# A change to a kernel

A Trainium2 kernel in raw Bass. Each change is traced through the code before it is run; then its result is given, and at the end why.

## The inputs

From the reference program:

~~~python
D_MODEL = 1024
BATCH = 1
SEQ = 512
DEPTH = 2
DEC_BATCH = 8
DEC_SEQ = 8
PAST_LEN = 1024
PAGE_SIZE = 128
HEAD_DIM = 64
N_A_LAYERS = DEPTH // 2
N_B_LAYERS = DEPTH - N_A_LAYERS
MIX_WIDTH = 3 * D_MODEL // 4
RWKV_HEADS = MIX_WIDTH // HEAD_DIM
MEM_HEADS = 4
MEM_WIDTH = MEM_HEADS * HEAD_DIM
MEM_TOKENS = 256
DIL_GROUPS = ((128, 1), (512, 4), (2048, 16))
N_GROUPS = len(DIL_GROUPS)
GROUP_HEADS = MIX_WIDTH // (N_GROUPS * HEAD_DIM)
DIL_WIDTH = GROUP_HEADS * HEAD_DIM
D_FF = -(-8 * D_MODEL // (3 * 256)) * 256
LORA_W = 64
LORA_A = 64
LORA_V = 32
LORA_G = 128
ROPE_THETA = 10000.0
NORM_EPS = 1e-6
LNX_EPS = HEAD_DIM * 1e-5
Q_BLOCK = 128
kernel_name = 'rwkv7_dilated_yoco_decoder'
~~~

The reference program's inputs, by name, type and shape:

~~~text
x_prompt: float32 [1, 512, 1024]
x_sample: float32 [8, 8, 1024]
state_wkv: float32 [1, 8, 12, 64, 64]
state_shift: float32 [1, 8, 1024]
cache_win_g0: float32 [8, 128, 2, 4, 64]
cache_win_g1: float32 [8, 512, 2, 4, 64]
cache_win_g2: float32 [8, 1024, 2, 4, 64]
cache_mem: float32 [2, 8, 256, 2, 4, 64]
mem_prompt: float32 [1, 256, 1024]
g_pre_mix: float32 [2, 1024]
g_post_mix: float32 [2, 1024]
g_pre_ffn: float32 [2, 1024]
g_post_ffn: float32 [2, 1024]
g_mem: float32 [2, 1024]
w_mem_kv: float32 [2, 1024, 512]
w_ffn_in: float32 [2, 1024, 5632]
w_ffn_out: float32 [2, 2816, 1024]
a_mu: float32 [1, 6, 1024]
a_w_in: float32 [1, 1024, 2560]
a_w0: float32 [1, 768]
a_w1: float32 [1, 1024, 64]
a_w2: float32 [1, 64, 768]
a_a0: float32 [1, 768]
a_a1: float32 [1, 1024, 64]
a_a2: float32 [1, 64, 768]
a_v0: float32 [0, 768]
a_v1: float32 [0, 1024, 32]
a_v2: float32 [0, 32, 768]
a_g1: float32 [1, 1024, 128]
a_g2: float32 [1, 128, 768]
a_k_k: float32 [1, 768]
a_k_a: float32 [1, 768]
a_r_k: float32 [1, 12, 64]
a_lnx_w: float32 [1, 768]
a_lnx_b: float32 [1, 768]
a_w_out: float32 [1, 1024, 1024]
g_kv: float32 [1024]
w_kv: float32 [1024, 1536]
b_w_in: float32 [1, 1024, 1024]
b_w_out: float32 [1, 512, 1024]
~~~

## The kernel

This version passes the check below. Parts that the changes do not touch are left out, as marked.

~~~python
import math
from contextlib import ExitStack
import concourse.bass as bass
from concourse import mybir
ALU = mybir.AluOpType
ACT = mybir.ActivationFunctionType
F32 = mybir.dt.float32
F32R = mybir.dt.float32r
AX_X = mybir.AxisListType.X
P = 128
D = 1024
KD = D // P
TP, NB, TS = 512, 8, 8
NS = NB * TS
T = TP + NS
HALF = T // 2
HD = 64
MIX = 3 * D // 4
CM = MIX // P
FF = 2816
KF = FF // P
C = 64
NCH = T // C
SAMPLE = NCH - 1
LEVELS = 6
SAMPLE_LEVELS = 3
MEMT = 256
SCALE = HD ** -0.5
NEG = -1e30
MU, G_PRE, G_POST, G_PRE_F, G_POST_F, G_MEM, G_KV, SHIFT = 0, 6, 8, 10, 12, 14, 16, 17
W0, A0, K_K, K_A, R_K, LNX_W, LNX_B = 25, 26, 27, 28, 29, 30, 31
NVEC, NVEC_D = 32, 25
# ... lines 33 to 39 stand in the diff
NCONST = _at
KEYS_S = 512 + 512 + 128 + 3 * NS
KEYS_P = TP + 2 * P
SLOT = CM * T
A_R, A_K, A_V, A_A, A_LW = [i * SLOT for i in range(5)]
A_CUM, A_TMP = A_R, A_V
BIG = KD * T
A_XD, A_XN, A_X1, A_X2 = [5 * SLOT + i * BIG for i in range(4)]
A_H0 = A_X2
A_WK = A_XD
A_G, A_CL = A_XN, A_XN + SLOT
A_BON = A_CL + 6912
A_KK = A_X2 + BIG
# ... lines 53 to 55 left out
A_FH, A_FL = 0, HF * T
A_XH = 2 * HF * T
# ... lines 58 to 69 left out
ARENA = A_RSTD + 2 * T
WCOL = 2048
RING = 3
def trunk(nc, I, O):
    units = []
    split_at = []
    tiles = 0
    def rows(w):
        return w.rearrange("(k p) n -> p k n", p=P)
    def add(src, nk, n, done, parts=P, split=False):
# ... lines 80 to 84 left out
    def add_cols(w, c0, n, nk, step=256, split=False):
        for c in range(c0, c0 + n, step):
            add(rows(w)[:, :, c:c + step], nk, step, step // P, split=split)
# ... lines 88 to 91 left out
    add(rows(I["a_w1"][0]), KD, 64, 1)
    END_W1 = tiles
    add(rows(I["a_a1"][0]), KD, 64, 1)
    END_A1 = tiles
    add(I["a_w2"][0].unsqueeze(1), 1, MIX, CM, 64)
    END_W = tiles
    add(I["a_a2"][0].unsqueeze(1), 1, MIX, CM, 64)
    END_A = tiles
    for u in range(CM // 2):
        add(rows(w_in)[:, :, MIX + u * 256:MIX + (u + 1) * 256], KD, 256, 2 if u == 0 else 4)
# ... lines 102 to 109 left out
    add(rows(I["a_g1"][0]), KD, 128, 1)
# ... lines 111 to 143 left out
    with ExitStack() as ctx:
        def sb(name, shape, dtype=F32):
            return ctx.enter_context(nc.sbuf_tensor(name, shape, dtype))
        def sem(name):
            return ctx.enter_context(nc.semaphore(name))
        banks = ctx.enter_context(nc.psum_tensor("banks", [P, 8, 512], F32))
# ... lines 150 to 163 left out
        qmem = sb("qmem", [P, 2, T])
        decay_end = sb("decay_end", [P, CM, 16])
        state = sb("state", [P, 2, CM, HD])
# ... lines 167 to 170 left out
        def const(name):
            a, b = CONSTS[name]
            return consts[:, a:b]
        def at(off, *dims, parts=P):
            n = 1
            for d in dims:
                n *= d
            v = arena[0:parts, off:off + n]
            names = [f"d{i}" for i in range(len(dims))]
            if len(dims) == 1:
                return v
            sizes = {k: d for k, d in zip(names, dims)}
            return v.rearrange(f"p ({' '.join(names)}) -> p {' '.join(names)}", **sizes)
        ident = const("ident")
        o_centred = consts[:, CONSTS["carry"][0]:CONSTS["carry"][0] + CM * C].rearrange("p (c v) -> p c v", c=CM)
# ... lines 186 to 195 left out
        h0 = at(A_H0, KD, T)
        xn = at(A_XN, KD, T)
        xd = at(A_XD, KD, T)
        xmix = [at(A_X1, KD, T), at(A_X2, KD, T)]
        sq0 = at(A_XD, KD, T)
        lora_mid = [arena[:, A_RSTD + i * T:A_RSTD + (i + 1) * T] for i in range(2)]
        ln_ms = arena[:, A_RSTD:A_RSTD + T]
        rstd = arena[:, A_RSTD + T:A_RSTD + 2 * T]
        R, K, V, A, LW, KK, BON, CUM, TMP, G = [at(o, CM, T) for o in (A_R, A_K, A_V, A_A, A_LW, A_KK, A_BON, A_CUM, A_TMP, A_G)]
        h = at(A_H, KD, T)
        sq_y, sq_h, sq_f = at(A_SQY, KD, T), at(A_SQH, KD, T), at(A_XH, KD, T)
        y = at(A_Y, KD, T)
        cat = at(A_CAT, KD, T)
        x_parts = [at_r(o, KD, T) for o in (A_XH, A_XL)]
        f_parts = [at_r(o, HF, T) for o in (A_FH, A_FL)]
        w_parts = [[at_r(A_WS + (2 * i + j) * WCOL, WCOL) for j in range(2)] for i in range(2)]
        gate = qmem
        def flat(v):
            return v.rearrange("p a b -> p (a b)")
        zero_rows = at(16640, 512)
        def wk(i, off=A_WK):
            return at(off + i * CM * C, CM, C)
        xt_all = [at(A_LW + j * CM * C, CM, C) for j in range(NCH)]
        inv_bufs = [[wk(4 * i + n) for n in range(4)] for i in range(2)]
# ... lines 220 to 226 stand in the diff
        order = [SAMPLE] + list(range(SAMPLE))
        groups = [(0, 1), (2, 3), (4, 5), (6, 7), (SAMPLE,)]
        def levels(j):
            return SAMPLE_LEVELS if j == SAMPLE else LEVELS
        def cols(j):
            return slice(j * C, (j + 1) * C)
        def hp(i):
            return slice(HD * i, HD * i + HD)
        def over(v, n):
            return v.unsqueeze(1).broadcast_to([v.shape[0], n, v.shape[1]])
        def each(v, n):
            return v.unsqueeze(2).broadcast_to([v.shape[0], v.shape[1], n])
# ... lines 239 to 243 left out
        PAIRS = NB // 2
# ... lines 245 to 248 left out
        W_D = TP + 2 * P
        att = [{}, {}]
        for l in range(2):
            a, o = att[l], ATT[l]
            a["cat"] = at(o["cat"], KD if l == 0 else 4, T)
# ... lines 254 to 256 left out
            a["qs"] = [at(o["qs"] + i * 512, NB, 2, 4 * TS) for i in range(1 if l == 0 else 4)]
            a["kt"] = [at(o["kt"] + i * 512, 2, MEMT) for i in range(4)]
            a["kv"] = [at(o["v"][i], 2, 512) for i in range(4)]
        kc, qc, vc = at(A_KC, CM, T), at(A_QC, CM, T), at(A_VC, CM, T)
        rot = [at(A_ROTK, CM, T), at(A_ROTQ, CM, T)]
        cos_sin = at(A_COS, 2, T)
# ... lines 263 to 322 left out
        zeroed = sem("zeroed")
        ident_in, consts_in, vrows_in, x_in, xs_in, mem_in = [sem(n) for n in (
            "ident_in", "consts_in", "vrows_in", "x_in", "xs_in", "mem_in")]
        weights_in = [sem(f"weights_in{i}") for i in range(RING)]
        tile_ready, tile_free = sem("tile_ready"), sem("tile_free")
        vec_t, vec_ready = sem("vec_t"), sem("vec_ready")
        xt_ready, xt_free = sem("xt_ready"), sem("xt_free")
        eps_set, mt_ready, mt_free, mem_g_ready = [sem(n) for n in (
            "eps_set", "mt_ready", "mt_free", "mem_g_ready")]
        sq_ready, ms_ready, rstd_ready = [sem(n) for n in ("sq_ready", "ms_ready", "rstd_ready")]
        xn_ready, xlast_ready, xlast_t, shift_ready = [sem(n) for n in (
            "xn_ready", "xlast_ready", "xlast_t", "shift_ready")]
        mix_ready = sem("mix_ready")
        vchain, achain = sem("vector_chain"), sem("scalar_chain")
        h_ready, h_saved, h_back = sem("h_ready"), sem("h_saved"), sem("h_back")
        w_hi, w_lo, x_hi, x_lo = [sem(n) for n in ("w_hi", "w_lo", "x_hi", "x_lo")]
        y_scaled, state_stored, states_stored = sem("y_scaled"), sem("state_stored"), sem("states_stored")
        kv_saved, kv_back, phase_a_stored = sem("kv_saved"), sem("kv_back"), sem("phase_a_stored")
        out_done, slid_done = sem("out_done"), sem("slid_done")
        mkt_t, mkt_ready = sem("mkt_t"), sem("mkt_ready")
        cat_ready = sem("cat_ready")
        gate_ready, f_ready = sem("gate_ready"), sem("f_ready")
        kk_ready, kk_sq, ss_clamped, kk_scale, rk_ready = [sem(n) for n in (
            "kk_ready", "kk_sq", "ss_clamped", "kk_scale", "rk_ready")]
        grown, shrunk, factors_ready = [sem(n) for n in ("grown", "shrunk", "factors_ready")]
        kk_scaled, kk_decayed, k_shrunk, shifted = [sem(n) for n in ("kk_scaled", "kk_decayed", "k_shrunk", "shifted")]
# ... lines 349 to 355 stand in the diff
            "u_psum", "u_sb", "sa_psum", "sa_sb", "o_psum", "o_sb", "ds_psum", "s_new", "on_ready")]
        dsm_psum, dsm_free, s0_scaled = sem("dsm_psum"), sem("dsm_free"), sem("s0_scaled")
        var_ready, gn_ready = sem("var_ready"), sem("gn_ready")
        st_t, st_out = sem("st_t"), sem("st_out")
        sm_s, sm_max, sm_exp, sm_p, sm_t, sm_pt = [sem(n) for n in (
            "sm_s", "sm_max", "sm_exp", "sm_p", "sm_t", "sm_pt")]
        qs_ready = sem("qs_ready")
        keys_in = [sem(f"keys_in{i}") for i in range(3)]
        vals_in = [sem(f"vals_in{i}") for i in range(4)]
        rows_in = [sem(f"rows_in{i}") for i in range(2)]
        cos_in, masks_in, rotated, v_copied = [sem(n) for n in ("cos_in", "masks_in", "rotated", "v_copied")]
        kv_stored = sem("kv_stored")
        block = ctx.enter_context(nc.Block())
        @block.sync
        def _(sp):
# ... lines 371 to 373 left out
            for src, r, n in ((I["a_mu"][0], MU, 6), (I["g_pre_mix"], G_PRE, 2), (I["g_post_mix"], G_POST, 2),
                              (I["g_pre_ffn"], G_PRE_F, 2), (I["g_post_ffn"], G_POST_F, 2), (I["g_mem"], G_MEM, 2),
                              (I["g_kv"].unsqueeze(0), G_KV, 1), (I["state_shift"][0], SHIFT, NB)):
# ... lines 377 to 390 left out
            def window_rows(b, kv, dst, landed_in):
                sp.dma_start(dst[0], I["cache_win_g1"][b, :, kv].rearrange("(m p) h d -> p m (h d)", p=P)).then_inc(landed_in, 16)
                for m in range(4):
                    rows16 = I["cache_win_g2"][b, m * 256:(m + 1) * 256, kv].rearrange("(j r) h d -> j r (h d)", r=16)
                    sp.dma_start(dst[1][:, m, :], rows16[:, 0:TS, :]).then_inc(landed_in, 16)
                sp.dma_start(dst[2], I["cache_win_g0"][b, :, kv].rearrange("p h d -> p (h d)")).then_inc(landed_in, 16)
# ... lines 397 to 465 left out
            def slid_rows(g, b, r0, r1):
                sp.dma_start(O[10 + g][b, r0:r1].rearrange("l k h d -> l (k h d)"),
                             I[f"cache_win_g{g}"][b, r0 + TS:r1 + TS].rearrange("l k h d -> l (k h d)")).then_inc(slid_done, 16)
            for n, (src, nk, w, _, parts) in enumerate(units):
# ... lines 470 to 478 left out
                dst = ring[0:parts, n % RING, 0:nk * w].rearrange("p (k n) -> p k n", k=nk)
                if len(src.shape) == 4:
                    for i in range(2):
                        sp.dma_start(dst[:, :, i * P:(i + 1) * P], src[:, :, i, :]).then_inc(weights_in[n % RING], 16)
                else:
                    sp.dma_start(dst, src).then_inc(weights_in[n % RING], 16)
        @block.gpsimd
        def _(pool):
            stores = [0]
            def store(dst, src):
                stores[0] += 1
                pool.dma_start(dst, src).then_inc(out_done, 16)
# ... lines 491 to 493 left out
            pool.dma_start(O[6][0, 0:TP].rearrange("(p r) k h d -> p (r k h d)", p=P).rearrange("p (n z) -> p n z", z=512),
                           over(zero_rows, 4)).then_inc(phase_a_stored, 16)
# ... lines 496 to 510 left out
            pool.dma_start(O[2][0, 0].rearrange("(c h) v k -> (h v) c k", h=2), prep[0][0]).then_inc(state_stored, 16)
# ... lines 512 to 514 left out
            def store_kv(dst, src):
                pool.dma_start(dst, src).then_inc(kv_stored, 16)
# ... lines 517 to 531 left out
        def _(pe):
            mm = nc.tensor.matmul
# ... lines 534 to 659 left out
            for i, end in enumerate((END_W1, END_A1)):
                w = take()
                pe.wait_ge(tile_free, end)
                for c in range(CM):
                    project(w, c * P, P, lora_mid[i].unsqueeze(1), 1, 64)
            def key_sums(c):
                pe.wait_ge(kk_sq, c + 1)
                project(const("pair").unsqueeze(1), 0, P, TMP[:, c:c + 1, :], 1)
# ... lines 668 to 682 left out
            for c in range(CM):
                project(const("pair").unsqueeze(1), 0, P, BON[:, c:c + 1, :], 1)
            w = take()
            pe.wait_ge(tile_free, END_G1)
            for c in range(CM):
                project(w, c * P, P, lora_mid[0].unsqueeze(1), 1)
            def pairs(bank, lhs, rhs):
                for c in range(CM):
                    for i in range(2):
                        last = mm(banks[hp(i), bank, c * C:(c + 1) * C], lhs(c, i), rhs(c, i), start=True, stop=True)
                return last
            def turned_head(bank, c0, src, i):
                return mm(banks[hp(i), bank, c0:c0 + HD], src, ident[hp(i), hp(i)], start=True, stop=True)
            def turned_pairs(bank, src):
                for c in range(CM):
                    for i in range(2):
                        last = turned_head(bank, c * C, src(c, i), i)
# ... lines 700 to 704 left out
            for grp in groups:
                for i, j in enumerate(grp):
                    pairs(4 * i, lambda c, q: KK[hp(q), c, cols(j)], lambda c, q: A[hp(q), c, cols(j)])
                    pairs(4 * i + 1, lambda c, q: A[hp(q), c, cols(j)],
                          lambda c, q: KK[hp(q), c, cols(j)]).then_inc(inv_l, 1)
                for lev in range(1, levels(grp[0])):
                    for i, j in enumerate(grp):
# ... lines 712 to 714 left out
                              lambda c, q: xt_all[j][hp(q), c, :]).then_inc(inv_y, 1)
                        turned_pairs(4 * i + 1, lambda c, q: xt_all[j][hp(q), c, :]).then_inc(inv_t, 1)
                    for i, j in enumerate(grp):
                        ny += 1
                        pe.wait_ge(inv_ysb, ny)
                        pe.wait_ge(inv_tsb, ny)
                        pairs(4 * i + 2, lambda c, q: inv_bufs[i][2][hp(q), c, :],
                              lambda c, q: inv_bufs[i][3][hp(q), c, :]).then_inc(inv_d, 1)
                nx += len(grp)
            pe.wait_ge(inv_x, nx)
            pe.wait_ge(s0_in, 16 * CM)
            def turn_states(bank, src, ready, free):
# ... lines 727 to 734 stand in the diff
            pe.wait_ge(s0_ready, CM)
            nturn = [0]
            def turn(lhs):
                n = nturn[0]
                nturn[0] += 1
                if n >= 3:
# ... lines 741 to 755 stand in the diff
                B_, K_, V_, Lak, Lrb, Lrk = prep[n % 2]
                sample = j == SAMPLE
                pe.wait_ge(turned_out, nturn[0])
# ... lines 759 to 781 stand in the diff
                pe.wait_ge(u_sb, n + 1)
                if n:
                    pe.wait_ge(o_sb, n)
                pairs(7, lambda c, q: xt_all[j][hp(q), c, :], lambda c, q: u_buf[hp(q), c, :]).then_inc(sa_psum, 1)
                if n:
                    pe.wait_ge(on_ready, n)
                    turn(lambda c, q: on_buf[(n - 1) % 2][hp(q), c, :])
                pe.wait_ge(sa_sb, n + 1)
# ... lines 790 to 814 stand in the diff
            turn(lambda c, q: on_buf[(NCH - 1) % 2][hp(q), c, :])
            pe.wait_ge(s_new, NCH)
            turned_pairs(6, lambda c, q: state[hp(q), NCH % 2, c, :]).then_inc(st_t, 1)
            pe.wait_ge(turned_out, nturn[0])
            pe.wait_ge(st_out, CM + 1)
            nt = [0]
            def next_turn(n_banks=2):
                n = nt[0]
                nt[0] += 1
                if n >= n_banks:
                    pe.wait_ge(sm_pt, n - n_banks + 1)
                return 8 - n_banks + n % n_banks
# ... lines 827 to 832 left out
            def memory_attention(l):
# ... lines 834 to 843 left out
                def mem_scores(n):
# ... lines 845 to 848 left out
                    if kind == "p":
                        for c in range(2):
                            for i in range(2):
                                last = mm(banks[:, s + i, c * MEMT:(c + 1) * MEMT], qmem[hp(i), c, x * P:(x + 1) * P],
                                          mkt[hp(i), c, :], start=True, stop=True)
                    else:
                        pe.wait_ge(sm_pt, keys_end[n])
                        for c in range(2):
                            for b in range(2):
                                last = mm(banks[32 * b:32 * b + 32, s, 0:MEMT], a["qs"][0][:, 2 * x + b, c, :],
# ... lines 859 to 869 left out
                def mem_values(n, turned_at):
# ... lines 871 to 874 left out
                    if kind == "p":
                        for c in range(2):
                            for m in range(2):
                                for i in range(2):
                                    v0, k0 = 256 + (2 * c + i) * HD, (2 * i + c) * MEMT + m * P
                                    last = mm(banks[hp(i), s, c * P:(c + 1) * P], mkv[:, m, v0:v0 + HD], pt[:, k0:k0 + P],
                                              start=(m == 0), stop=(m == 1))
                    else:
                        for b in range(2):
                            for c in range(2):
                                t0 = 32 * b + 16 * c
                                for m in range(2):
                                    last = mm(banks[:, s, t0:t0 + 16], a["kv"][2 * (x % 2) + b][:, m, 256 + c * P:256 + (c + 1) * P],
# ... lines 888 to 903 left out
            def window_attention():
                q0 = 2 * NMEM
                def win_pair(n):
                    r, c = DIL[n]
                    tok = slice(r, TP, 4)
# ... lines 909 to 948 left out
            def cached_attention():
# ... lines 950 to 982 left out
                def cached_values(n):
# ... lines 984 to 987 left out
                    for m in range(6):
                        for part in range(2):
                            for i in range(2):
# ... lines 991 to 994 left out
                                r0 = 64 * part + 32 * i
# ... lines 996 to 1066 left out
            for m in range(5):
                tok = slice(m * P, (m + 1) * P) if m < 4 else slice(TP, T)
# ... lines 1069 to 1087 left out
        def _(act):
# ... lines 1089 to 1091 left out
            def link(ins):
                chain[0] += 1
                ins.then_inc(achain, 1)
# ... lines 1095 to 1100 left out
            def square(dst, src, k):
                f(dst[:, k, :], src[:, k, :], ACT.Square).then_inc(sq_ready, 1)
# ... lines 1103 to 1130 left out
            for k in range(KD):
                act.wait_ge(xt_ready, k + 1)
                f(h0[:, k, 0:TP], banks[:, 4 + k % 2, :], ACT.Copy).then_inc(xt_free, 1)
            act.wait_ge(xt_ready, KD + 1)
            f(h0[:, :, TP:T], banks[:, 7, :].rearrange("p (k n) -> p k n", k=KD), ACT.Copy).then_inc(xt_free, 1)
# ... lines 1136 to 1156 left out
            for c in range(CM):
                drain_tile(A[:, c, :], ACT.Sigmoid, bias=vec[:, c, A0:A0 + 1])
            def key_scales(q):
# ... lines 1160 to 1162 left out
                f(flat(part), flat(part), ACT.Exp, scale=-0.5, bias=const("ln_shift")).then_inc(kk_scale, 1)
            for c in range(CM):
                drain_tile(K[:, c, :], ACT.Copy)
                act.wait_ge(kk_ready, c + 1)
                f(TMP[:, c, :], KK[:, c, :], ACT.Square).then_inc(kk_sq, 1)
# ... lines 1168 to 1181 left out
            for c in range(CM):
                drain_tile(R[:, c, :], ACT.Copy)
            act.wait_ge(k_shrunk, 1)
            for c in range(CM):
                drain_tile(V[:, c, :], ACT.Copy)
# ... lines 1187 to 1192 left out
            for grp in groups:
                for i, j in enumerate(grp):
                    nl += 1
                    act.wait_ge(inv_l, nl)
                    f(flat(inv_bufs[i][0]), banks[:, 4 * i, 0:CM * C], ACT.Copy).then_inc(inv_lsb, 1)
                for lev in range(1, levels(grp[0])):
                    for i, j in enumerate(grp):
                        ny += 1
                        act.wait_ge(inv_y, ny)
                        f(flat(inv_bufs[i][3]), banks[:, 4 * i, 0:CM * C], ACT.Copy).then_inc(inv_ysb, 1)
                        act.wait_ge(inv_t, ny)
                        f(flat(inv_bufs[i][2]), banks[:, 4 * i + 1, 0:CM * C], ACT.Copy).then_inc(inv_tsb, 1)
            for c in range(CM):
                act.wait_ge(s0_t, c + 1)
                f(s0t[:, c, :, :].rearrange("p b v -> p (b v)"), banks[:, c % 2, :], ACT.Copy).then_inc(s0_ready, 1)
            nturn = [0]
            def turned_to(dst, to_chunk=None):
# ... lines 1210 to 1212 left out
                f(dst, banks[:, n % 3, 0:CM * C].rearrange("p (c v) -> p c v", c=CM), ACT.Copy).then_inc(turned_out, 1)
# ... lines 1214 to 1218 left out
            for n, j in enumerate(order):
                act.wait_ge(u_psum, n + 1)
                f(flat(u_buf), banks[:, 6, 0:CM * C], ACT.Copy).then_inc(u_sb, 1)
# ... lines 1222 to 1228 left out
                f(flat(sa_buf), banks[:, 7, 0:CM * C], ACT.Copy).then_inc(sa_sb, 1)
# ... lines 1230 to 1233 left out
                act.wait_ge(o_psum, n + 1)
                f(flat(o_buf[n % 2]), banks[:, 7, 0:CM * C], ACT.Copy).then_inc(o_sb, 1)
                if not n:
                    for c in range(CM):
                        act.wait_ge(st_t, c + 1)
                        f(s0_raw[:, :, c, :], banks[:, 4 + c % 2, :].rearrange("p (b k) -> p b k", b=NB), ACT.Copy).then_inc(st_out, 1)
# ... lines 1240 to 1245 left out
            f(flat(prep[0][0]), banks[:, 6, 0:CM * C], ACT.Copy).then_inc(st_out, 1)
# ... lines 1247 to 1252 left out
            def turned_blocks(dst, c0, n, m=P, n_banks=2):
                b = next_turned(n_banks)
                return f(dst, banks[0:m, b, c0:c0 + n], ACT.Copy).then_inc(sm_pt, 1)
# ... lines 1256 to 1425 left out
            for buf in rot:
                for c in range(CM):
                    drain_tile(buf[:, c, :], ACT.Copy)
            for m in range(5):
                for q in range(3):
# ... lines 1431 to 1433 left out
                    if m < 4:
                        dst = kv_tok[:, m, :, :].rearrange("p k n -> p (k n)")[:, q * 512:(q + 1) * 512]
                    else:
                        dst = kv_new.rearrange("p k n -> p (k n)")[:, q * 512:(q + 1) * 512]
                    f(dst, banks[0:(P if m < 4 else NS), 6 + b % 2, :], ACT.Copy).then_inc(sm_pt, 1)
# ... lines 1439 to 1455 left out
        def _(dve):
            v = nc.vector
            chain = [0]
            def link(ins):
                chain[0] += 1
                ins.then_inc(vchain, 1)
                dve.wait_ge(vchain, chain[0])
            v.memset(small[:, 38:39], 1e-6).then_inc(eps_set, 1)
            v.memset(state[:, 1], 0.0).then_inc(s_new, 1)
            dve.wait_ge(mt_free, 4)
            dve.wait_ge(vec_ready, 1)
            for l in range(2):
                v.tensor_tensor(mem_g[:, l], mem_t, each(vec[:, :, G_MEM + l], MEMT), ALU.mult).then_inc(mem_g_ready, 1)
            def normed(dst, src, g, last_sem, n=KD):
                for k in range(n):
                    ins = v.scalar_tensor_tensor(dst[:, k, :], src[:, k, :], vec[:, k, g:g + 1], rstd, ALU.mult, ALU.mult)
                ins.then_inc(last_sem, 1)
# ... lines 1473 to 1483 left out
            v.tensor_copy(small[:, 36:37], const("eps")).then_inc(xlast_ready, 1)
            def mix(dst, i):
                for k in range(KD):
                    ins = v.scalar_tensor_tensor(dst[:, k, :], xd[:, k, :], vec[:, k, MU + i:MU + i + 1], xn[:, k, :], ALU.mult, ALU.add)
                ins.then_inc(mix_ready, 1)
# ... lines 1489 to 1495 left out
            for c in range(CM):
                ins = v.tensor_tensor_scan(CUM[:, c, :], const("carry"), LW[:, c, :], 0.0, ALU.mult, ALU.add)
# ... lines 1498 to 1502 left out
            for c in range(CM):
                ins = v.tensor_scalar(TMP[:, c, :], A[:, c, :], 1.0, vec[:, c, K_A:K_A + 1], ALU.subtract, ALU.mult)
            link(ins)
# ... lines 1506 to 1509 left out
            def scale_keys(q):
                dve.wait_ge(kk_scale, q + 1)
                part = KK[:, q * 3:q * 3 + 3, :]
                v.tensor_tensor(flat(part), flat(part), flat(TMP[:, q * 3:q * 3 + 3, :]), ALU.mult).then_inc(kk_scaled, 1)
            for c in range(CM):
                dve.wait_ge(tile_free, K_AT[c])
                v.tensor_scalar(KK[:, c, :], K[:, c, :], vec[:, c, K_K:K_K + 1], None, ALU.mult)
                v.scalar_tensor_tensor(K[:, c, :], TMP[:, c, :], 1.0, K[:, c, :], ALU.add, ALU.mult).then_inc(kk_ready, 1)
# ... lines 1518 to 1523 left out
            v.tensor_tensor(flat(A), flat(A), flat(KK), ALU.mult)
            dve.wait_ge(grown, 1)
            v.scalar_tensor_tensor(flat(KK), flat(KK), -1.0, flat(LW), ALU.mult, ALU.mult).then_inc(kk_decayed, 1)
# ... lines 1527 to 1530 left out
            v.tensor_tensor(flat(A), flat(A), flat(TMP), ALU.mult)
            mix(xn, 5)
            dve.wait_ge(grown, 2)
            v.tensor_copy(decay_end[:, :, 0:8], LW[:, :, C - 1:TP:C])
            v.tensor_copy(decay_end[:, :, 8:16], LW[:, :, TP + TS - 1:T:TS])
            dve.wait_ge(tile_free, END_R)
            for c in range(CM):
                ins = v.scalar_tensor_tensor(BON[:, c, :], R[:, c, :], vec[:, c, R_K:R_K + 1], K[:, c, :], ALU.mult, ALU.mult)
            ins.then_inc(rk_ready, 1)
            dve.wait_ge(rk_ready, 1)
            v.tensor_tensor(flat(K), flat(K), flat(TMP), ALU.mult).then_inc(k_shrunk, 1)
            v.tensor_tensor(flat(R), flat(R), flat(LW), ALU.mult).then_inc(factors_ready, 1)
            dve.wait_ge(tile_free, END_G1)
            for c in range(CM):
                dve.wait_ge(tile_ready, END_G1 + c + 1)
                v.tensor_tensor(halves(BON[:, c, :]), bankpair(END_G1 + c), halves(V[:, c, :]), ALU.mult).then_inc(tile_free, 1)
            def level(n):
                a = CONSTS["level"][0] + n * C
                return over(consts[:, a:a + C], CM)
            def bank6(b):
                return banks[:, b, 0:CM * C].rearrange("p (c v) -> p c v", c=CM)
            nl = nd = 0
            dve.wait_ge(factors_ready, 1)
            for grp in groups:
                if nl:
                    dve.wait_ge(inv_x, nl + nd)
                for i, j in enumerate(grp):
                    nl += 1
                    dve.wait_ge(inv_l, nl)
                    link(v.tensor_tensor(xt_all[j], bank6(4 * i + 1), over(const("level0_t"), CM), ALU.mult))
                    v.tensor_tensor(xt_all[j], xt_all[j], over(const("ids"), CM), ALU.add)
                    dve.wait_ge(inv_lsb, nl)
                    v.tensor_tensor(inv_bufs[i][1], inv_bufs[i][0], level(1), ALU.mult).then_inc(inv_x, 1)
                for lev in range(1, levels(grp[0])):
                    for i, j in enumerate(grp):
                        nd += 1
                        if lev + 1 < levels(j):
                            dve.wait_ge(inv_y, nd)
                            v.tensor_tensor(inv_bufs[i][1], inv_bufs[i][0], level(lev + 1), ALU.mult)
                        dve.wait_ge(inv_d, nd)
                        v.tensor_tensor(xt_all[j], bank6(4 * i + 2), xt_all[j], ALU.add).then_inc(inv_x, 1)
            def spread_queries(dst, src):
                link(v.memset(dst, 0.0))
                for c in range(2):
                    for i in range(2):
                        hd = 2 * c + i
# ... lines 1577 to 1582 stand in the diff
            for c in range(CM):
# ... lines 1584 to 1597 stand in the diff
                for m, name in enumerate(("before", "upto", "upto")):
                    dve.wait_ge(intra, 3 * n + m + 1)
                    v.tensor_tensor(prep[n % 2][3 + m], bank6(3 + m), over(const(name + ("_s" if s else "")), CM),
                                    ALU.mult).then_inc(intra_out, 1)
            def centre(n):
                o = o_buf[n % 2]
                dve.wait_ge(o_sb, n + 1)
                link(v.tensor_reduce(small[:, 6:12], o, AX_X, ALU.add))
                link(v.tensor_scalar(small[:, 12:18], small[:, 6:12], -1.0 / HD, None, ALU.mult))
                link(v.tensor_tensor(o_centred, o, each(small[:, 12:18], HD), ALU.add))
                link(v.tensor_tensor(on_buf[n % 2], o_centred, o_centred, ALU.mult))
                v.tensor_reduce(small[:, 18:24], on_buf[n % 2], AX_X, ALU.add).then_inc(var_ready, 1)
            def scale_outputs(n):
                dve.wait_ge(gn_ready, n + 1)
                v.tensor_tensor(on_buf[n % 2], o_centred, each(small[:, 30:36], HD), ALU.mult).then_inc(on_ready, 1)
            cat0 = att[0]["cat"]
            def finish(n):
                j = cols(order[n])
                dve.wait_ge(turned_out, 4 * (n + 1) + (6 if n < NCH - 2 else 3 if n == NCH - 2 else 0))
                link(v.tensor_tensor(R[:, :, j], R[:, :, j], G[:, :, j], ALU.mult))
                return v.tensor_tensor(cat0[:, 0:CM, j], R[:, :, j], BON[:, :, j], ALU.add)
            mask_batches(KK)
            intra_of(0)
            for n, j in enumerate(order):
                if not n:
                    dve.wait_ge(u_psum, 1)
# ... lines 1624 to 1642 stand in the diff
                else:
                    scale_outputs(n - 1)
                    if n + 1 < NCH:
                        intra_of(n + 1)
                    dve.wait_ge(ds_psum, n)
                    after = state[:, (n + 1) % 2]
                    link(v.tensor_tensor(after, bank6(6), state[:, n % 2], ALU.add))
                    v.tensor_tensor(after, after, each(decay_end[:, :, j], HD), ALU.mult).then_inc(s_new, 1)
                    centre(n)
                    finish(n - 1)
            scale_outputs(NCH - 1)
            finish(NCH - 1).then_inc(cat_ready, 1)
            def memory_attention(l):
# ... lines 1656 to 1665 left out
                def mem_normalise(n):
                    dve.wait_ge(sm_exp, q0 + n + 1)
                    p = att[l]["p"][n % 2]
                    if MEM[n][0] == "p":
                        link(v.reciprocal(stat(n, RECIP, P, 4), stat(n, SUM, P, 4)))
                        p = p.rearrange("p (j k) -> p j k", j=4)
                        v.tensor_tensor(p, p, each(stat(n, RECIP, P, 4), MEMT), ALU.mult).then_inc(sm_p, 1)
# ... lines 1673 to 1681 left out
            def window_attention():
                q0 = 2 * NMEM
                def win_maxima(q):
                    s = win_scores(q)
                    dve.wait_ge(sm_s, q0 + q + 1)
                    link(v.tensor_tensor_reduce(s, s, mask_p[:, DIL[q // 2][0], :], 1.0, -3e38, ALU.add, ALU.max, stat(q, MAX)))
# ... lines 1688 to 1701 left out
            def cached_attention():
                q0 = 2 * NMEM + 2 * len(DIL)
                for n in range(PAIRS):
# ... lines 1705 to 1707 left out
                    v.tensor_tensor_reduce(s[:, 1152:KEYS_S], s[:, 1152:KEYS_S], mask_new[:, n, :], 1.0, -3e38, ALU.add, ALU.max, m[:, 1:2])
                    link(v.tensor_tensor_reduce(s[:, 0:1152], s[:, 0:1152], mask_cached, 1.0, -3e38, ALU.add, ALU.max, m[:, 0:1]))
# ... lines 1710 to 1734 left out
            def low_input(src, k, g=None):
# ... lines 1736 to 1738 left out
                if g is None:
                    ins = v.tensor_tensor(lo, src[:, k, :], hi, ALU.subtract)
                else:
                    ins = v.scalar_tensor_tensor(lo, src[:, k, :], vec[:, k, g:g + 1], hi, ALU.mult, ALU.subtract)
                ins.then_inc(x_lo, 1)
            def split_normed(norm, g, x_gain=None):
                dve.wait_ge(rstd_ready, norm + 1)
                for k in range(KD + 2):
# ... lines 1747 to 1749 left out
                    if 1 <= k <= KD:
                        dve.wait_ge(y_scaled, ns[0] - (1 if k < KD else 0))
                        v.tensor_tensor(h[:, k - 1, :], h[:, k - 1, :], y[:, k - 1, :], ALU.add).then_inc(h_ready, 1)
# ... lines 1753 to 1759 left out
            def add_normed(norm, g):
                dve.wait_ge(rstd_ready, norm + 1)
                for k in range(KD + 1):
# ... lines 1763 to 1765 left out
                    if k:
                        dve.wait_ge(y_scaled, ns[0] - (1 if k < KD else 0))
                        v.tensor_tensor(h[:, k - 1, :], h[:, k - 1, :], y[:, k - 1, :], ALU.add).then_inc(h_ready, 1)
# ... lines 1769 to 1775 left out
            def feed_forward(l, norm):
                split_normed(norm, G_POST + l, G_PRE_F + l)
                dve.wait_ge(rstd_ready, norm + 2)
                for half in range(2):
# ... lines 1780 to 1793 left out
                    for c in range(KD):
                        if half:
                            n = ffn_in_end[KF * (l + 1) - 1] + c
                            dve.wait_ge(tile_ready, n + 1)
                            v.tensor_tensor(halves(y[:, c, :]), bankpair(n), halves(y[:, c, :]), ALU.add).then_inc(tile_free, 1)
# ... lines 1799 to 1811 left out
            for n, x in enumerate((kc, qc)):
                dve.wait_ge(tile_free, END_QKV + CM * (n + 1))
                v.tensor_tensor(x, x, over(cos_sin[:, 0, :], CM), ALU.mult)
                link(v.tensor_tensor(rot[n], rot[n], over(cos_sin[:, 1, :], CM), ALU.mult))
                v.tensor_tensor(x, x, rot[n], ALU.add).then_inc(rotated, 1)
# ... lines 1817 to 1833 left out
_OUTS = [(1, TP, D), (NB, TS, D), (1, 1, 12, HD, HD), (1, 1, D), (1, 128, 2, 4, HD), (1, 512, 2, 4, HD),
         (1, 1024, 2, 4, HD), (2, 1, 256, 2, 4, HD), (1, NB, 12, HD, HD), (1, NB, D), (NB, 128, 2, 4, HD),
         (NB, 512, 2, 4, HD), (NB, 1024, 2, 4, HD)]
_UNUSED = ("a_v0", "a_v1", "a_v2")
def constants():
    import numpy as np
    f = np.float32
    p = np.arange(P)
    out = np.zeros((P, NCONST), f)
    def put(name, v):
        a, b = CONSTS[name]
        out[:, a:b] = v
    put("ident", np.eye(P))
    put("mean", np.full((P, P), 1.0 / D))
    put("pair", p[:, None] // HD == p[None] // HD)
    swap = np.zeros((P, P))
    for to in range(P):
        d = to % HD
        swap[to + HD // 2 if d < HD // 2 else to - HD // 2, to] = -1.0 if d < HD // 2 else 1.0
    put("swap", swap)
    t = np.arange(T)
    put("carry", np.broadcast_to(np.where(t < TP, t % C != 0, (t - TP) % TS != 0), (P, T)))
    s, q = (p % C)[:, None], np.arange(C)[None]
    put("before", s < q)
    put("upto", s <= q)
    put("before_s", (s < q) & (s // TS == q // TS))
    put("upto_s", (s <= q) & (s // TS == q // TS))
# ... lines 1861 to 1868 stand in the diff
    half = HD // 2
    inv = f(10000.0) ** (-np.arange(half, dtype=f) / f(half))
    pos = np.concatenate([np.arange(TP), 1024 + np.tile(np.arange(TS), NB)]).astype(f)
    ang = pos[:, None] * inv[None]
    cs = np.stack([np.cos(ang), np.sin(ang)], 0).astype(f)
    cos_sin = np.ascontiguousarray(cs.transpose(2, 0, 1)[p % half])
    def bias(ok):
        return np.where(ok, 0.0, NEG).astype(f)
    r = np.arange(4)[None, :, None]
    off = (4 * p[:, None, None] + r) - np.arange(TP)[None, None]
    g0 = bias((off >= 0) & (off <= 128))
    du = p[:, None] - p[None]
    same = np.concatenate([bias(du >= 0), bias((du >= 0) & (du % 4 == 0))], 1)
    mask_p = np.concatenate([g0, np.broadcast_to(same[:, None], (P, 4, 2 * P))], 2)
    row = np.arange(64)
    tq, bq = (row % TS)[:, None], (row // 32)[:, None]
    k1, k0, k2 = np.arange(512)[None], np.arange(128)[None], np.arange(512)[None]
    parts = [bias((k1 >= tq) & ((k1 - tq) % 4 == 0)), bias((k2 % TS == tq) & (k2 >= 0)), bias(k0 >= tq)]
    new = np.arange(NS)[None]
    for g in range(NB // 2):
        for dil in (1, 4, 16):
            d = tq - new % TS
            parts.append(bias((new // TS == 2 * g + bq) & (d >= 0) & (d % dil == 0)))
    new_rows = np.stack([np.concatenate(parts[3 + 3 * g:6 + 3 * g], 1) for g in range(NB // 2)], 1)
    return {"consts": out, "cos_sin": cos_sin, "mask_p": mask_p.astype(f),
            "mask_cached": np.concatenate(parts[:3], 1).astype(f), "mask_new": new_rows.astype(f)}
def kernel(**inputs):
    import numpy as np
# ... lines 1897 to 1899 left out
    arrays, ins = {}, {}
    given = {n: a for n, a in inputs.items() if n not in _UNUSED}
    for name, a in {**given, **constants()}.items():
        a = np.ascontiguousarray(a)
        arrays[f"in_{name}"] = a
        ins[name] = nc.dram_tensor(f"in_{name}", a.shape, mybir.dt.from_np(a.dtype), kind="ExternalInput").ap()
    outs = [nc.dram_tensor(f"out_{i}", s, F32, kind="ExternalOutput").ap() for i, s in enumerate(_OUTS)]
    trunk(nc, ins, outs)
    r = run_bass_kernel_spmd(nc, [arrays], core_ids=[0])
    return tuple(r.results[0][f"out_{i}"] for i in range(len(_OUTS)))
~~~

## The check

Each version is built for the chip and then run in the instruction-level simulator with its race detector on. The run must end, and the outputs must be finite and agree with the reference within bounds. A version can fail by a data race, a semaphore race, a deadlock, NaN or inf, wrong values, a read of memory that it has not written, or a refusal by the build. The simulator fills memory that was never written with NaN and refuses most reads of bytes that still belong to an earlier tile.

## Change 1, to the kernel above

~~~diff
--- before.py
+++ after.py
@@ -33,7 +33,7 @@
 CONSTS, _at = {}, 0
 for _n, _w in (("ident", 128), ("mean", 128), ("pair", 128), ("swap", 128), ("carry", T),
                ("before", C), ("upto", C), ("before_s", C), ("upto_s", C), ("level", LEVELS * C), ("level0_t", C),
-               ("ids", C), ("in_batch", NB * C), ("of_batch", NB), ("eps", 1), ("lnx_eps", 1),
+               ("ids", C), ("in_batch", NB * 32), ("of_batch", 4), ("eps", 1), ("lnx_eps", 1),
                ("ln_shift", 1)):
     CONSTS[_n] = (_at, _at + _w)
     _at += _w
@@ -220,7 +220,8 @@
         prep = [[wk(n) for n in range(6)], [wk(n, A_CL) for n in range(6)]]
         u_buf, sa_buf = wk(6), wk(7)
         s0t = at(A_CL, CM, NB, HD)
-        masked = at(A_CL + CM * NB * HD, CM, NB, HD)
+        masked_t = at(A_CL + CM * NB * HD, CM, NB, 32)
+        masked_v = [at(A_CL + CM * NB * HD + q * CM * 4 * HD, CM, 4, HD) for q in range(2)]
         s0_raw = at(A_CL + CM * NB * HD, NB, CM, HD)
         o_buf = [wk(8), at(A_CL + 2 * CM * NB * HD, CM, C)]
         on_buf = [wk(9), at(A_CL + 2 * CM * NB * HD + CM * C, CM, C)]
@@ -349,7 +350,7 @@
         inv_l, inv_lsb, inv_y, inv_ysb, inv_t, inv_tsb, inv_d, inv_x = [sem(n) for n in (
             "inv_l", "inv_lsb", "inv_y", "inv_ysb", "inv_t", "inv_tsb", "inv_d", "inv_x")]
         s0_in, s0_t, s0_ready = sem("s0_in"), sem("s0_t"), sem("s0_ready")
-        masked_ready = sem("masked_ready")
+        masked_ready, tokens_scaled = sem("masked_ready"), sem("tokens_scaled")
         turned, turned_out = sem("turned"), sem("turned_out")
         intra, intra_out = sem("intra"), sem("intra_out")
         u_psum, u_sb, sa_psum, sa_sb, o_psum, o_sb, ds_psum, s_new, on_ready = [sem(n) for n in (
@@ -727,8 +728,8 @@
                 for c in range(CM):
                     if c >= 2:
                         pe.wait_ge(free, c - 1)
-                    for i in range(2):
-                        for b in range(NB):
+                    for b in range(NB):
+                        for i in range(2):
                             last = turned_head(bank + c % 2, b * HD, src(b, c, i), i)
                     last.then_inc(ready, 1)
             turn_states(0, lambda b, c, i: s0_raw[hp(i), b, c, :], s0_t, s0_ready)
@@ -741,15 +742,34 @@
                     pe.wait_ge(turned_out, n - 2)
                 turned_pairs(n % 3, lhs).then_inc(turned, 1)
             def prepare(n, j):
-                for x in (A, K, V):
-                    turn(lambda c, q: x[hp(q), c, cols(j)])
+                if j == SAMPLE:
+                    pe.wait_ge(tokens_scaled, 1)
+                    for x in (o_buf[0], on_buf[0]):
+                        turn(lambda c, q: x[hp(q), c, :])
+                    turn(lambda c, q: V[hp(q), c, cols(j)])
+                else:
+                    for x in (A, K, V):
+                        turn(lambda c, q: x[hp(q), c, cols(j)])
                 for m, (a, b) in enumerate(((K, KK), (A, R), (K, R))):
                     if n:
                         pe.wait_ge(intra_out, 3 * (n - 1) + m + 1)
                     pairs(3 + m, lambda c, q: a[hp(q), c, cols(j)], lambda c, q: b[hp(q), c, cols(j)]).then_inc(intra, 1)
-            def group(out, terms):
-                for m, (a, b) in enumerate(terms):
-                    last = mm(out, a, b, start=(m == 0), stop=(m == len(terms) - 1))
+            def head_pair(bank, c, terms):
+                for m, (lhs, rhs) in enumerate(terms):
+                    for i in range(2):
+                        last = mm(banks[hp(i), bank, c * C:(c + 1) * C], lhs(i), rhs(i), start=(m == 0), stop=(m == len(terms) - 1))
+                return last
+            def from_states(bank, c, rest):
+                for b4 in range(4):
+                    for g in range(2):
+                        for i in range(2):
+                            b = 4 * g + b4
+                            r0 = HD * i + 32 * g
+                            mm(banks[r0:r0 + 32, bank, c * C:(c + 1) * C], masked_t[hp(i), c, b, :], s0t[hp(i), c, b, :],
+                               start=(b4 == 0), stop=False)
+                for m, (lhs, rhs) in enumerate(rest):
+                    for i in range(2):
+                        last = mm(banks[hp(i), bank, c * C:(c + 1) * C], lhs(i), rhs(i), start=False, stop=(m == len(rest) - 1))
                 return last
             prepare(0, order[0])
             for n, j in enumerate(order):
@@ -759,23 +779,19 @@
                 pe.wait_ge(intra_out, 3 * (n + 1))
                 if n:
                     pe.wait_ge(s_new, n)
-                def from_state(c, i, chan):
-                    if sample:
-                        return [(masked[hp(i), c, b, :], s0t[hp(i), c, b, :]) for b in range(NB)]
-                    return [(chan[hp(i), c, cols(j)], state[hp(i), n % 2, c, :])]
+                def products(bank, chan, rest):
+                    for c in range(CM):
+                        terms = [(lambda i, x=x, c=c: x[hp(i), c, :], lambda i, y=y, c=c: y[hp(i), c, :]) for x, y in rest]
+                        if sample:
+                            last = from_states(bank, c, terms)
+                        else:
+                            last = head_pair(bank, c, [(lambda i: chan[hp(i), c, cols(j)], lambda i: state[hp(i), n % 2, c, :])] + terms)
+                    return last
                 def outputs_of_chunk():
-                    for c in range(CM):
-                        for i in range(2):
-                            last = group(banks[hp(i), 7, c * C:(c + 1) * C],
-                                         from_state(c, i, R) + [(Lrb[hp(i), c, :], sa_buf[hp(i), c, :]),
-                                                                (Lrk[hp(i), c, :], V_[hp(i), c, :])])
-                    last.then_inc(o_psum, 1)
+                    products(7, R, [(Lrb, sa_buf), (Lrk, V_)]).then_inc(o_psum, 1)
                 if sample:
                     pe.wait_ge(masked_ready, 1)
-                for c in range(CM):
-                    for i in range(2):
-                        last = group(banks[hp(i), 6, c * C:(c + 1) * C],
-                                     from_state(c, i, KK) + [(Lak[hp(i), c, :], V_[hp(i), c, :])])
+                last = products(6, KK, [(Lak, V_)])
                 last.then_inc(u_psum, 1)
                 if n + 1 < NCH and not sample:
                     prepare(n + 1, order[n + 1])
@@ -790,25 +806,25 @@
                 if sample:
                     pe.wait_ge(masked_ready, 2)
                     outputs_of_chunk()
-                    for q, tok in enumerate((B_, K_)):
-                        pe.wait_ge(masked_ready, 3 + q)
-                        for c in range(CM):
-                            m = q * CM + c
-                            if m >= 2:
-                                pe.wait_ge(dsm_free, m - 1)
-                            for i in range(2):
-                                last = mm(banks[hp(i), 4 + m % 2, :], tok[hp(i), c, :],
-                                          masked[hp(i), c, :, :].rearrange("p b v -> p (b v)"), start=True, stop=True)
-                            last.then_inc(dsm_psum, 1)
-                    pe.wait_ge(s0_scaled, 1)
+                    pe.wait_ge(masked_ready, 4)
+                    for c in range(CM):
+                        if c >= 2:
+                            pe.wait_ge(dsm_free, c - 1)
+                        for g in range(2):
+                            for q, tok in enumerate((K_, B_)):
+                                for i in range(2):
+                                    t0 = HD * i + 32 * g
+                                    last = mm(banks[hp(i), 2 * (c % 2) + g, 0:256], tok[t0:t0 + 32, c, :],
+                                              masked_v[q][t0:t0 + 32, c, :, :].rearrange("p b v -> p (b v)"), start=(q == 0), stop=(q == 1))
+                        last.then_inc(dsm_psum, 1)
+                    pe.wait_ge(dsm_free, CM)
                     turn_states(4, lambda b, c, i: s0t[hp(i), c, b, :], st_t, st_out)
                     pe.wait_ge(st_out, CM)
                     prepare(n + 1, order[n + 1])
                 else:
                     for c in range(CM):
-                        for i in range(2):
-                            last = group(banks[hp(i), 6, c * C:(c + 1) * C],
-                                         [(B_[hp(i), c, :], sa_buf[hp(i), c, :]), (K_[hp(i), c, :], V_[hp(i), c, :])])
+                        last = head_pair(6, c, [(lambda i: K_[hp(i), c, :], lambda i: V_[hp(i), c, :]),
+                                                (lambda i: B_[hp(i), c, :], lambda i: sa_buf[hp(i), c, :])])
                     last.then_inc(ds_psum, 1)
                     outputs_of_chunk()
             pe.wait_ge(on_ready, NCH)
@@ -1577,6 +1593,11 @@
                         ins = v.tensor_copy(dst[hp(i), :, c, hd * TS:(hd + 1) * TS],
                                             src[hp(i), c, TP:T].rearrange("p (b t) -> p b t", b=NB))
                 return ins
+            for buf, x in ((o_buf[0], A), (on_buf[0], K)):
+                for c in range(CM):
+                    ins = v.tensor_tensor(buf[:, c, :].rearrange("p (b t) -> p b t", b=NB), x[:, c, TP:T].rearrange("p (b t) -> p b t", b=NB),
+                                          each(decay_end[:, c, 8:16], TS), ALU.mult)
+            ins.then_inc(tokens_scaled, 1)
             spread_queries(att[0]["qs"][0], qmem[:, :, :]).then_inc(qs_ready, 1)
             for c in range(CM):
                 v.scalar_tensor_tensor(BON[:, c, :], BON[:, c, :], vec[:, c, LNX_B:LNX_B + 1], G[:, c, :], ALU.add, ALU.mult)
@@ -1584,14 +1605,15 @@
                 ins = v.tensor_scalar(G[:, c, :], G[:, c, :], vec[:, c, LNX_W:LNX_W + 1], None, ALU.mult)
             link(ins)
             dve.wait_ge(s0_t, CM)
-            def mask_batches(src, out=masked):
-                inb = const("in_batch").rearrange("p (b t) -> p b t", b=NB)
+            def mask_batches(src):
+                inb = const("in_batch").rearrange("p (g b t) -> p g b t", g=2, b=4)
                 for c in range(CM):
-                    ins = v.tensor_tensor(masked[:, c], src[:, c, TP:T].unsqueeze(1).broadcast_to([P, NB, C]), inb, ALU.mult)
+                    halves_ = src[:, c, TP:T].rearrange("p (g t) -> p g t", g=2).unsqueeze(2).broadcast_to([P, 2, 4, 32])
+                    ins = v.tensor_tensor(masked_t[:, c].rearrange("p (g b) t -> p g b t", g=2), halves_, inb, ALU.mult)
                 ins.then_inc(masked_ready, 1)
-            def mask_rows(src):
+            def mask_rows(dst, src):
                 for c in range(CM):
-                    ins = v.tensor_tensor(masked[:, c], over(src[:, c, :], NB), each(const("of_batch"), HD), ALU.mult)
+                    ins = v.tensor_tensor(dst[:, c], over(src[:, c, :], 4), each(const("of_batch"), HD), ALU.mult)
                 ins.then_inc(masked_ready, 1)
             def intra_of(n):
                 s = order[n] == SAMPLE
@@ -1624,19 +1646,16 @@
                     mask_batches(R)
                     dve.wait_ge(o_psum, 1)
                     dve.wait_ge(sa_sb, 1)
-                    mask_rows(sa_buf)
-                    for m in range(2 * CM):
-                        if m == CM:
-                            dve.wait_ge(dsm_psum, CM)
-                            mask_rows(prep[0][2])
-                        dve.wait_ge(dsm_psum, m + 1)
-                        s = s0t[:, m % CM].rearrange("p b v -> p (b v)")
-                        ins = v.tensor_tensor(s, banks[:, 4 + m % 2, :], s, ALU.add)
-                        ins.then_inc(dsm_free, 1)
-                    dve.wait_ge(dsm_free, 2 * CM)
+                    mask_rows(masked_v[0], prep[0][2])
+                    mask_rows(masked_v[1], sa_buf)
                     for c in range(CM):
                         ins = v.tensor_tensor(s0t[:, c], s0t[:, c], each(decay_end[:, c, 8:16], HD), ALU.mult)
                     ins.then_inc(s0_scaled, 1)
+                    dve.wait_ge(s0_scaled, 1)
+                    for c in range(CM):
+                        dve.wait_ge(dsm_psum, c + 1)
+                        s = s0t[:, c].rearrange("p (g b) v -> p g (b v)", g=2)
+                        v.tensor_tensor(s, banks[:, 2 * (c % 2):2 * (c % 2) + 2, 0:256], s, ALU.add).then_inc(dsm_free, 1)
                     centre(0)
                     dve.wait_ge(st_t, CM)
                     intra_of(1)
@@ -1861,8 +1880,8 @@
     put("level", np.concatenate([(((s >> n) & 1) == 1) & ((q >> n) == (s >> n) - 1) for n in range(LEVELS)], 1))
     put("level0_t", ((q & 1) == 1) & (s == q - 1))
     put("ids", s == q)
-    put("in_batch", np.broadcast_to((np.arange(NB)[:, None] == (np.arange(C) // TS)[None]).reshape(-1), (P, NB * C)))
-    put("of_batch", s // TS == np.arange(NB)[None])
+    put("in_batch", np.broadcast_to((np.arange(NB)[:, None] % 4 == (np.arange(32) // TS)[None]).reshape(-1), (P, NB * 32)))
+    put("of_batch", s % 32 // TS == np.arange(4)[None])
     put("eps", 1e-6)
     put("lnx_eps", HD * 1e-5)
     put("ln_shift", 10 * np.log(2.0))
~~~

### Trace

1. Hunks in order.
 - Constants: `in_batch` becomes 256 columns, `of_batch` 4.
 - Arena: `masked` becomes `masked_t` plus two `masked_v`.
 - Semaphores: `tokens_scaled` is new.
 - `turn_states`: `b` and `i` swap loops.
 - PE: `prepare` turns `o_buf[0]` and `on_buf[0]` for the sample chunk. `group` becomes `head_pair` and `from_states`, both writing banks 6 and 7.
 - PE state update: banks 4 and 5 become 0 to 3, with 32-row operands.
 - DVE: token scaling, both masks, and the s0t update (`s0_scaled`, `dsm_psum`, `dsm_free`).
 - `constants()`: the new masks.

2. Constants. `in_batch` is (8,1)%4 == (32,)//8, giving (8,32), flattened to 256 = NB*32. `of_batch` is `s % 32 // TS == np.arange(4)[None]`, shape (128,4), width 4. Shapes and widths agree, and the table shrinks by 260 columns.

3. Arena addresses. SLOT is 6*576 = 3456, BIG 4608, so A_XD = 17280, A_XN = 21888 and A_CL = 25344. s0t is 25344 to 28416. `masked_t` holds 6*8*32 = 1536: 28416 to 29952. `masked_v[0]` has the same range; `masked_v[1]` is 29952 to 31488. `o_buf[1]` begins at 31488, so it is clear. s0_raw covers 28416 to 31488, as `masked` did.
 Can `masked_v[0]` overwrite `masked_t` while PE reads it? The last PE reader is `outputs_of_chunk()`, whose last matmul increments `o_psum`. DVE runs `dve.wait_ge(o_psum, 1)` before `mask_rows(masked_v[0], prep[0][2])`. The Trainium skill's TensorE page says matmuls complete in program order, so the earlier readers are done too. For s0_raw, `mask_batches` follows `dve.wait_ge(s0_t, CM)`, and ACT refills s0_raw only on `st_t`, which PE raises after the update matmuls. Both overlaps are ordered.

4. Scaled tokens. `o_buf[0]` = wk(8), 20352 to 20736; `on_buf[0]` = wk(9), up to 21120. `inv_bufs` uses wk(0) to wk(7). The earlier owner xd is read by `mix` on DVE, and DVE writes these buffers much later, after the inverse. A and K have their final factors before `factors_ready`, on which DVE waits; `decay_end` is written before that. Each operand is [P,8,8].
 Does PE read them only after the write? `pe.wait_ge(tokens_scaled, 1)` precedes the turns, and the single increment sits on the last DVE instruction. Later writers: ACT fills `o_buf[0]` after `o_psum`, and `centre(0)` writes `on_buf[0]` after `dve.wait_ge(o_sb, n + 1)`; the PE turns precede both.
 Turn count stays three, so `turned_out` arithmetic holds. Intra products still take unscaled A and K through `((K, KK), (A, R), (K, R))`.

5. `mask_batches`. Source [P,64] is split into (2,32), unsqueezed to [P,2,1,32] and broadcast to [P,2,4,32]. Output and mask have the same shape. The source has three free dimensions with steps 32, 0, 1. The Trainium skill's DVE operand page gives this instruction class three 3-D patterns, and partitions are a separate count on the SBUF page, so it fits. `mask_rows` gives [P,4,64] on all sides.

6. `from_states`, c = 0. At b4 = 0 the order is g=0,i=0 (partitions 0 to 31, b=0), g=0,i=1 (64 to 95), g=1,i=0 (32 to 63, b=4), g=1,i=1 (96 to 127). Each has `start` and clears its own bank × quadrant. b4 = 3 adds b = 3 and 7. Token row 32g+t with t//8 == b%4 picks up state b = 4g + t//8, which is right.
 The `rest` matmuls span 64 partitions with `start=False`; both quadrants have their bits set at columns c*64, so they add. At c = 1 the starts clear bits of column block 0, whose group has ended. c = 5 is the same.
 Do row tiles collide? Rows hp(i) always reach quadrants of hp(i), so one bank × quadrant sees only one row tile.

7. `head_pair` and `products`. The lambdas bind x, y, c by default or are called within the same iteration. i alternates between disjoint quadrants; m = 0 starts, the last stops. In the chunk update K_,V_ comes before B_,sa_buf, merely another order of addition. `products` returns the last matmul, so `u_psum` and `o_psum` are raised on completion.

8. State update. For c = 0: g = 0 uses rows 0 to 31 and 64 to 95 into bank 0; g = 1 uses rows 32 to 63 and 96 to 127 into bank 1. c = 1 uses banks 2 and 3; c = 5 too. Within one bank × quadrant there is one row tile, so the row-tile warning is met. q = 0 starts with K_ and `masked_v[0]` (V), q = 1 adds B_ and `masked_v[1]` (sa). Output is 256 columns, within the bank.
 The tile starts 32 and 96 are among the positions 0/32/64/96 that the TensorE page accepts, and both operands share t0. A stricter rule in the builder is not shown.

9. Banks 0 to 3 ownership. Turns 0 to 2 used 0, 1, 2 and are drained by `pe.wait_ge(turned_out, nturn[0])`; bank 3 by `intra_out` ≥ 3. Initial state copies from 0 and 1 are drained by `s0_ready`. At c = 2 PE waits `dsm_free` ≥ 1, at c = 5 ≥ 4. DVE at c waits `dsm_psum` ≥ c+1, raised once per c after both g. After `pe.wait_ge(dsm_free, CM)` the next turns may take banks 0 to 2. `turn_states(4, ...)` writes 4 and 5, whose intra reads ended with `intra_out` 3.

10. DVE order and values. masked_ready reaches 1 (KK), 2 (R), 3 and 4 (rows); PE waits 1, 2, 4. DVE scales s0t after `o_psum`, so PE has read it; `dve.wait_ge(s0_scaled, 1)` precedes the additions. Result is s0*decay + scaled delta, equal to the old (s0+delta)*decay, since each token carries its own batch's decay. s viewed [P,2,256] matches banks [P,2,256], batch 4g+b.
 Deadlock? PE needs masked_ready 4, which DVE reaches from `o_psum` and `sa_sb`, both earlier. The removed PE wait on `s0_scaled` is covered by `dsm_free` CM, incremented after it.

11. `turn_states` reorder: the same 16 matmuls, columns b*64 in both halves, each start/stop alone; the increment is on the last. ACT writes prep[1], which overlaps s0t, only after later PE turns, while DVE writes its part after `dve.wait_ge(st_t, CM)`.

12. Weighing. No fault was found. The riskiest access is `masked_v[0]` over `masked_t`, closed by `dve.wait_ge(o_psum, 1)`; next comes the reuse of banks 0 to 3, closed by the `turned_out`, `intra_out` and `dsm_free` waits. What remains is a possible builder refusal of a 32-row operand at partition 96, which the printed lines do not support. Forecast: the version should pass.

Verdict before the run: it passes the check (chance of passing: 83 in 100).

### Result

The version passed the check. It also gave the right result on a Trainium2 chip.

## Why change 1 passed

A near version failed with a data race:

~~~text
PsumBankConflict: PSUM bank conflict (core 0): PE WRITE(banks) and the earlier PE WRITE(banks) both use PSUM bank 4, partitions 0-31, and nothing orders them: the earlier instruction is PE instruction #2723 and engine PE is only synchronized with PE instructions through #2720. PSUM collision: two Tensor Engine matmuls from different row tiles (stationary operands at SBUF partitions 0 and 32, tiling mode 32x64) write the same PSUM bank quadrant (partitions 0-63 and 0-63) without ordering. The PE array runs different row tiles of one tiling mode concurrently; on trn2 this is NRT error 1004 (PSUM_COLLISION) at 4 or more fp32 columns per matmul and silently wrong sums at 1-2 columns.
[cut]
~~~

From that version to this one:

~~~diff
--- before.py
+++ after.py
@@ -815,5 +815,5 @@
                                 for i in range(2):
                                     t0 = HD * i + 32 * g
-                                    last = mm(banks[hp(i), 4 + c % 2, g * 256:(g + 1) * 256], tok[t0:t0 + 32, c, :],
+                                    last = mm(banks[hp(i), 2 * (c % 2) + g, 0:256], tok[t0:t0 + 32, c, :],
                                               masked_v[q][t0:t0 + 32, c, :, :].rearrange("p b v -> p (b v)"), start=(q == 0), stop=(q == 1))
                         last.then_inc(dsm_psum, 1)
@@ -1655,6 +1655,6 @@
                     for c in range(CM):
                         dve.wait_ge(dsm_psum, c + 1)
-                        s = s0t[:, c].rearrange("p b v -> p (b v)")
-                        v.tensor_tensor(s, banks[:, 4 + c % 2, :], s, ALU.add).then_inc(dsm_free, 1)
+                        s = s0t[:, c].rearrange("p (g b) v -> p g (b v)", g=2)
+                        v.tensor_tensor(s, banks[:, 2 * (c % 2):2 * (c % 2) + 2, 0:256], s, ALU.add).then_inc(dsm_free, 1)
                     centre(0)
                     dve.wait_ge(st_t, CM)
~~~

The riskiest place is the state update. Its stationary operand is `tok[t0:t0 + 32, c, :]` with `t0 = HD * i + 32 * g`, so `g` = 0 and 1 are different 32-row tiles. Yet both write the same output partitions, `hp(i)`. In the near version both also wrote bank `4 + c % 2`, at columns `g * 256`. Disjoint columns do not help.

The message reports PE writes to bank 4, partitions 0-31, from stationary operands at SBUF partitions 0 and 32, with nothing ordering the later write after the earlier one, #2723: PE is synchronized only through #2720. The pair is likely `g` = 0 and `g` = 1 of `i` = 0 at one even `c`.

The message states the rule: row tiles of one tiling mode run concurrently and must not write the same bank quadrant without ordering. The PSUM page says the same; in-order matmul completion is not enough here.

Now the output is `banks[hp(i), 2 * (c % 2) + g, 0:256]`. Bank 0 takes only tiles 0 and 64, bank 1 only 32 and 96, and within a bank the two tiles use different quadrants. Banks 2 and 3 repeat this for odd `c`. The two `q` terms that accumulate use the same row tile. `pe.wait_ge(dsm_free, c - 1)` guards reuse of a bank.

DVE reads both banks as `[P, 2, 256]` and views `s0t` with `g=2`, so batch 4g+b meets its own sum.

The trace in hindsight. Step 8 decided it: "Within one bank × quadrant there is one row tile". That is the property the near version lacked. Step 6 made the same check for banks 6 and 7, where rows `hp(i)` reach only quadrants of `hp(i)`.

Step 12 ranked `masked_v[0]` over `masked_t` as the riskiest access; the near run points to the row tiles instead, though the overlap is indeed ordered by `dve.wait_ge(o_psum, 1)`.

The passing build settles the doubt about 32-row operands at partition 96, and the chip run also gave the right result. Parts of steps 9 and 11 rest on left-out lines: the waits in the ACT drain of the turns, and the ACT writes to `prep[1]`.

To carry over. When a matmul's contraction is split into 32-row slices on different partitions, check that no two row tiles write the same PSUM bank and quadrant unordered, even at disjoint columns. Then check that the reader's view follows the new banks.
